# A change to a kernel

A Trainium2 kernel in raw Bass. Each change is traced through the code before it is run; then its result is given, and at the end why.

## The inputs

From the reference program:

~~~python
D_MODEL = 1024
BATCH = 1
SEQ = 256
DEPTH = 2
CTX_LEN = 256
GRID_W = 64
NORM_EPS = 1e-6
ML_HEADS = 4
ML_DK = 256
ML_DV = 256
ML_W = ML_HEADS * ML_DV
ML_CHUNK = 128
DA_HEADS = 8
DA_DH = 64
DA_DV = 2 * DA_DH
DA_QK_W = DA_HEADS * 2 * DA_DH
DA_V_W = DA_HEADS * DA_DV
Q_BLOCK = 128
ROPE_BASE = 10000.0
FN_GROUPS = 4
FN_GC = 256
FN_W = FN_GROUPS * FN_GC
N_BRANCH = 3
D_FF = -(-8 * D_MODEL // (3 * 256)) * 256
IN_SPLITS = (ML_DK * ML_HEADS, ML_DK * ML_HEADS, ML_W, ML_W, 4 * ML_HEADS,
             DA_QK_W, DA_QK_W, DA_V_W, FN_W, N_BRANCH * D_MODEL)
D_IN = sum(IN_SPLITS)
DEPTH_2 = 1
MIX_WIDTH = D_MODEL
HG_WIDTH = MIX_WIDTH // 2
HG_HEADS = 4
HG_DK = HG_WIDTH // HG_HEADS
HG_CHUNK = 64
S5_WIDTH = MIX_WIDTH - HG_WIDTH
S5_GROUP = 16
S5_GROUPS = S5_WIDTH // S5_GROUP
S5_STATE = 64
IN_WIDTH = 4 * HG_WIDTH + S5_WIDTH
PEER_HEADS = 8
PEER_NKEYS = 128
PEER_EXPERTS = PEER_NKEYS * PEER_NKEYS
PEER_TOPK = 16
PEER_QDIM = 256
PEER_HALF = PEER_QDIM // 2
def setup_inputs(seed=0):
    out = dict(first_inputs(seed))
    for name, value in second_inputs(seed + 1).items():
        if name != "x":
            out[name + "_2"] = value
    return out
def setup_inputs(seed=0):
    import zlib
    import numpy as np
    out = dict(_drawn_inputs(seed))
    spreads = {}
    factors = {'norm_g': 4.022,
     'ml_head_g': 8.0,
     'da_lam': 6.959,
     'da_head_g': 8.0,
     'ada_b_2': 5.743,
     'norm_mix_w_2': 8.0,
     'norm_ffn_w_2': 49.148,
     'hg_lower_bounds_2': 8.0,
     'hg_gnorm_w_2': 24.313,
     's5_a_re_2': 64.0,
     's5_a_im_2': 26.696,
     's5_log_dt_2': 31.848,
     's5_b_re_2': 36.52,
     's5_b_im_2': 37.2,
     's5_c_re_2': 38.416,
     's5_c_im_2': 31.856,
     's5_glu_w_2': 6.065,
     's5_glu_b_2': 64.0,
     'final_norm_w_2': 8.389}
    for name, (base, spread) in spreads.items():
        noise = np.random.default_rng([zlib.crc32(name.encode()), seed]).standard_normal(out[name].shape)
        drawn = base * np.exp(spread * noise) if base else spread * noise
        out[name] = __import__('jax').numpy.asarray(drawn.astype(out[name].dtype))
    for name, factor in factors.items():
        out[name] = (out[name] * factor).astype(out[name].dtype)
    return out
~~~

## The kernel

This version passes the check below. Parts that the changes do not touch are left out, as marked.

~~~python
import math
from contextlib import ExitStack, contextmanager
from itertools import chain
import numpy as np
import concourse.bass as bass
from concourse import mybir
F32 = mybir.dt.float32
U32 = mybir.dt.uint32
I32 = mybir.dt.int32
ALU = mybir.AluOpType
ACT = mybir.ActivationFunctionType
AX = mybir.AxisListType
P = 128
D = 1024
KT = D // P
NCTX, NLAT = 256, 256
T = NCTX + NLAT
DEPTH = 2
EPS = 1e-6
CHUNK = 256
SLOTS = 4
BANKS = 8
ML_HEADS, ML_D = 4, 256
DA_HEADS, DA_DH = 8, 64
FN_GROUPS, FN_C = 4, 256
D_FF = -(-8 * D // (3 * 256)) * 256
COL_Q, COL_K, COL_V, COL_O, COL_GATE = 0, 1024, 2048, 3072, 4096
COL_DAQ = COL_GATE + 4 * ML_HEADS
COL_DAK, COL_DAV = COL_DAQ + 1024, COL_DAQ + 2048
COL_FN = COL_DAV + 1024
COL_MERGE = COL_FN + 1024
ML_COLUMNS, DA_COLUMNS, FN_COLUMNS = (COL_K, COL_Q, COL_O, COL_V), (COL_DAQ, COL_DAK, COL_DAV), (COL_FN,)
# ... lines 33 to 36 left out
S5_CHUNKS = NLAT // S5_STEP
PEER_H, PEER_K, PEER_N = 8, 16, 128
PEER_SLOTS = PEER_H * PEER_K
# ... lines 40 to 46 stand in the diff
VEC = {}
def _pack_columns():
    at = 0
    for name, width in (("c", 24), ("b_ada", 2 * 48), ("norm_g", 2 * 2 * KT), ("ml_head_g", 2 * KT), ("da_head_g", 2 * KT),
# ... lines 51 to 66 left out
class Chain:
    def __init__(self, engine, semaphore):
        self.engine, self.semaphore, self.n = engine, semaphore, 0
    def mark(self, instruction):
        instruction.then_inc(self.semaphore, 1)
        self.n += 1
        return self.n
    def wait(self, n=None):
        self.engine.wait_ge(self.semaphore, self.n if n is None else n)
    def __call__(self, instruction):
        self.mark(instruction)
        self.wait()
class Core:
    def __init__(self, nc, ctx):
        self.nc = nc
        def sb(name, shape, dtype=F32):
            return ctx.enter_context(nc.sbuf_tensor(name, shape, dtype))
        self.cst = sb("constants_sb", [P, N_CST])
        self.vec = sb("vectors_sb", [P, N_VEC])
        self.x = sb("stream", [P, KT, T])
        self.h = sb("normed", [P, KT, T])
        self.big = sb("branches", [P, 3 * KT, T])
        self.mg = sb("merged", [P, KT, T])
        self.ring = sb("weight_ring", [P, SLOTS, KT, CHUNK])
# ... lines 91 to 97 stand in the diff
        self.work = sb("work", [P, 15360])
        self.first_product = sb("first_product", [P, 2, NCTX])
        self.psum = ctx.enter_context(nc.psum_tensor("banks", [P, BANKS, 512], F32))
        self.banks = [self.psum[:, i, :] for i in range(BANKS)]
# ... lines 102 to 105 left out
        self.product = sem("product")
        self.drained = sem("drained")
        self.vec_done = sem("vec_done")
        self.act_done = sem("act_done")
        self.pool_done = sem("pool_done")
        self.vec_out = sem("vec_out")
        self.act_out = sem("act_out")
# ... lines 113 to 116 left out
        self.turned = sem("turned")
# ... lines 118 to 120 left out
        self.powers = sem("powers")
        self.ranked = sem("ranked")
        self.copied = sem("copied")
        self.cleared = sem("cleared")
        self.merged = sem("merged")
        self.averaged = sem("averaged")
        self.inverted = sem("inverted")
        self.rooted = sem("rooted")
        self.scaled = sem("scaled")
        self.moved = sem("moved")
        self.carried = sem("carried")
        self.paired = sem("paired")
# ... lines 133 to 155 left out
        self.conditioned = sem("conditioned")
        self.lambdas_loaded = sem("lambdas_loaded")
        self.stream_loaded = [sem(f"stream_loaded{i}") for i in range(2)]
        self.chunk_loaded = [sem(f"chunk_loaded{i}") for i in range(START_TILES * P // CHUNK)]
# ... lines 160 to 247 left out
    def constant(self, name):
        at, width = CST[name]
        return self.cst[:, at:at + width]
    def vector(self, name, lo=0, hi=None):
        at, width = VEC[name]
        return self.vec[:, at + lo:at + (width if hi is None else hi)]
# ... lines 254 to 272 left out
def rows(w):
# ... lines 274 to 277 left out
def fetch(c, engine, loads, wait_free=None):
# ... lines 279 to 286 left out
class Modulation:
    def __init__(self, c, a, parts, rows=(), at=ADA_AT, group=ADA_GROUP, n_rows=3, spare=None):
        self.c, self.a, self.asked = c, a, rows
        self.groups = [(which, t0, min(group, hi - t0), conditions)
                       for which, lo, hi, conditions in parts for t0 in range(lo, hi, group)]
        self.parts = parts
        if rows:
            c.rows_n += 1
        self.turn = c.rows_n
        self.before = c.ada_used_n
# ... lines 297 to 300 left out
        self.rows = c.work[:, at:at + n_rows * D].rearrange("p (a d) -> p a d", d=D)
# ... lines 302 to 309 left out
    def gpsimd(self, pool):
        c = self.c
        if self.asked:
            lo, hi = self.asked
            pool.dma_start(self.rows[:, lo:hi, :], self.a["condition_rows"][lo:hi].partition_broadcast(P)
                           ).then_inc(c.rows_loaded, 16)
        for i, (which, t0, nt, _) in enumerate(self.groups):
            n = self.before + i
            if n >= ADA_SLOTS:
                pool.wait_ge(c.ada_used, n - ADA_SLOTS + 1)
            pool.dma_start(self.slots[n % ADA_SLOTS][:, 0:nt, :], self.a["ada_turned"][which, :, t0:t0 + nt, :]
                           ).then_inc(c.ada_loaded[n % ADA_SLOTS], 16)
    def scalar(self, act):
        c = self.c
        if self.asked:
            lo, hi = self.asked
            act.wait_ge(c.rows_loaded, 16 * self.turn)
            act.activation(self.rows[:, lo:hi, :], self.rows[:, lo:hi, :], ACT.Silu).then_inc(c.rows_ready, 1)
    def vector(self, dve, chain):
        for _ in self.tiles(dve):
            pass
    def tiles(self, dve):
        c = self.c
        dve.wait_ge(c.rows_ready, self.turn)
        n = self.summed
        for i, (which, t0, nt, conditions) in enumerate(self.groups):
# ... lines 336 to 338 left out
            for t in range(nt):
                for condition in conditions:
# ... lines 341 to 344 left out
                    last = dve.tensor_tensor_reduce(out=out, in0=slot[:, t, :], in1=self.rows[:, row, :], scale=1.0,
                                                    scalar=0.0, op0=ALU.mult, op1=ALU.add,
                                                    accum_out=c.mods[which][:, t0 + t, condition:condition + 1])
# ... lines 348 to 350 left out
            dve.sem_inc(c.ada_used, 1)
            if i == len(self.groups) - 1:
                for which, lo, hi, conditions in self.parts:
                    name, base = (("b_ada", 48 * which) if which < 2 else ("ada_b_2", 0))
                    for condition in conditions:
                        out = c.mods[which][:, lo:hi, condition]
                        dve.tensor_tensor(out, out, c.vector(name, base + lo, base + hi), ALU.add).then_inc(c.ada_summed, 1)
# ... lines 358 to 482 stand in the diff
    lo = 0 if full else NCTX
    n = T - lo
    first = lo // NCTX
    tiles = [t for t in range(4) if t * P >= lo]
    streams = range(first, 2)
    H, PAIRS, FG = ML_HEADS, DA_HEADS // 2, FN_GROUPS
    had = list(c.ahead_n)
    def at(lo_, *shape):
        view = c.work[:, lo_:lo_ + math.prod(shape)]
# ... lines 492 to 509 left out
    headg, stats = at(COL_AT + 80, KT), at(COL_AT + 88, 2 * len(tiles), 8)
    assert COL_AT + 88 + 64 < 15360
    eps = at(COL_AT + 152, 1)
    scratch = c.mg[:].rearrange("p k t -> p (k t)")
# ... lines 514 to 519 stand in the diff
    q, k = ([at(HALF * i + which * 2 * T, 2, T) for i in range(2)] for which in range(2))
    v = [at(HALF * i + 4 * T, 4, 2 * P) for i in range(2)]
    rot = at(6 * T, 2, NLAT)
    pr, aw = at(A_AT, 4, T), at(A_AT + 4 * T, 2, T)
    sq, rs = (at(A_AT + (6 + i) * T, T) for i in range(2))
    aT = [c.mg[:, 4 * half:4 * half + 4, :] for half in range(2)]
# ... lines 526 to 550 left out
    def jobs_to_end_of(piece):
        kind, turn, i = pieces[piece]
# ... lines 553 to 557 left out
    def column(piece):
        kind, turn, i = pieces[piece]
# ... lines 560 to 580 left out
    def da_steps():
        for pair in range(PAIRS):
            for number in range(DA_JOBS):
                item = (pair * per_pair + number) if full else (pair * per_pair + number // 2 if number % 2 == 0 else None)
                if pair + 1 < PAIRS:
                    yield item, "da", pair + 1, number
                elif full:
# ... lines 588 to 590 left out
        for extra in range(3):
            yield items + extra, None, 0, 0
    with c.stage() as block:
# ... lines 594 to 599 stand in the diff
            for piece in range(SLOTS, len(pieces)):
                if piece == 6:
                    sp.wait_ge(c.gate_lowered, 1)
                    sp.dma_start(a["rows"][:, 0:2], out_rows[0:H, 0:2]).then_inc(c.gate_stored, 16)
                    sp.wait_ge(c.gate_stored, 16)
                    rows_of(0)
                    rows_of(1)
                if piece in (10, 14):
                    head = piece // 4
                    sp.wait_ge(c.ml_shifted, 8 * (head - 1))
                    rows_of(head)
                sp.wait_ge(c.product, jobs_to_end_of(piece - SLOTS))
                col = column(piece)
                sp.dma_start(c.ring[:, piece % SLOTS], w_in[:, :, col:col + CHUNK]).then_inc(c.loaded[piece % SLOTS], 16)
            fetch(c, sp, following, lambda s: sp.wait_ge(c.product, jobs_to_end_of(len(pieces) - SLOTS + s)))
        @block.tensor
        def _(pe):
# ... lines 617 to 650 left out
            def gate_turn():
                pe.wait_ge(c.gate_lowered, 1)
                pe.wait_ge(c.gate_raised, 1)
                for x, source in enumerate((g, e)):
                    for d in range(2):
                        for j in range(4):
                            col = 32 * x + (4 * d + j) * H
# ... lines 658 to 712 left out
                    last = pe.matmul(proj_bank(tile)[:, half * NLAT:(half + 1) * NLAT], c.constant("turn"),
                                     x[pair % 2][:, half, NCTX:T], start=True, stop=True)
# ... lines 715 to 728 left out
            def turn(i):
                if not 0 <= i < items:
                    return
                pe.wait_ge(c.da_mixed, i + 1)
                pe.wait_ge(c.da_spread, i)
                summed = len([x for x in range(i) if ends_half(x - 2)])
                if summed:
                    pe.wait_ge(c.da_averaged, summed)
                for j in range(keys(i) // P):
                    last = pe.transpose(c.banks[4][:, j * P:(j + 1) * P], aw[:, i % 2, j * P:(j + 1) * P], c.constant("ident"))
                last.then_inc(c.da_turned, 1)
# ... lines 740 to 833 left out
        @block.scalar
        def _(act):
            def gate_inputs():
                act.wait_ge(c.gate_product, 1)
                for j in range(4):
                    act.activation(gates[0:H, j, :], c.banks[0][32 * j:32 * j + H, :], ACT.Identity,
                                   bias=c.vector("gate_b", layer, layer + 1)[32 * j:32 * j + H]).then_inc(c.gate_in, 1)
            def gate_logs():
                act.wait_ge(c.gate_folded, 1)
# ... lines 843 to 848 stand in the diff
            def open_gate(head, half):
                tile = head * ML_JOBS + 4 + half
                act.wait_ge(c.product, tile + 1)
                if head >= 2:
                    act.wait_ge(c.ml_placed, (head - 1) * len(tiles))
                act.activation(ml_o[head % 2][:, half, lo:T], proj_bank(tile)[:, lo:T], ACT.Sigmoid).then_inc(c.opened, 1)
            def raise_(head, j):
                for d in range(2):
                    a0, a1 = reach(d, j)
                    act.wait_ge(c.ml_shifted, 8 * head + 2 * j + d + 1)
                    act.activation(A[d][:, j, a0:a1], A[d][:, j, a0:a1], ACT.Exp).then_inc(c.ml_raised, 1)
# ... lines 860 to 865 left out
            def ml_level(head, x):
# ... lines 867 to 870 left out
                act.activation(hs[done % 2], hs[done % 2], ACT.Copy, scale=stat[:, done % 2, 6:7]).then_inc(c.ml_leveled, 1)
            def powers(i):
# ... lines 873 to 875 left out
                for x in range(2):
                    u = (2 * i + x) % 4
                    act.activation(pr[:, u, 0:keys(i)], c.banks[u][:, 0:keys(i)], ACT.Exp, bias=stats[:, i % per_pair, x:x + 1],
                                   scale=DA_DH ** -0.5, accum_out=stats[:, i % per_pair, 2 + x:3 + x]).then_inc(c.da_exp, 1)
            def spread(i):
                pair, half, t = place_of(i)
                act.wait_ge(c.da_turned, i + 1)
                act.activation(aT[half][:, 0:keys(i) // P, t * P:(t + 1) * P],
                               c.banks[4][:, 0:keys(i)].rearrange("p (j t) -> p j t", t=P), ACT.Copy).then_inc(c.da_spread, 1)
            def square(i):
                act.wait_ge(c.da_out, i // per_half + 1)
                act.activation(sq[:, lo:T], c.banks[5][:, 0:n], ACT.Square).then_inc(c.da_squared, 1)
            def root(i):
# ... lines 889 to 891 left out
                act.activation(rs[:, lo:T], c.banks[4][:, 0:n], ACT.Ln, scale=1.0 / P, bias=eps).then_inc(c.da_averaged, 1)
                act.wait_ge(c.da_averaged, i // per_half + 1)
                act.activation(rs[:, lo:T], rs[:, lo:T], ACT.Exp, scale=-0.5).then_inc(c.da_rooted, 1)
            def fn_spread(group):
                for x, s in enumerate(streams):
                    act.wait_ge(c.fn_turned, len(streams) * group + x + 1)
# ... lines 898 to 900 left out
                    turned = c.banks[2 * (group % 2) + s].rearrange("p (h n) -> p h n", h=2)
                    act.activation(by_part[group % 2][:, :, 0, s, :], turned[:, :, 0:EVEN], ACT.Copy).then_inc(c.fn_spread, 1)
                    act.activation(by_part[group % 2][:, :, 1, s, 1:ODD + 1], turned[:, :, EVEN:FN_C], ACT.Copy).then_inc(c.fn_spread, 1)
            def fn_lift(group):
                act.wait_ge(c.fn_even, group + 1)
# ... lines 906 to 911 stand in the diff
            open_gate(0, 0)
            open_gate(0, 1)
            for head in range(H):
                for step in range(ML_JOBS):
                    if step < 4:
                        raise_(head, step)
                    if head + 1 < H and step in (5, 6):
                        open_gate(head + 1, step - 5)
                    x = step - OUT_STEP - 1
                    if 0 <= x < len(tiles):
# ... lines 922 to 941 left out
        @block.vector
        def _(dve):
            chain = Chain(dve, c.vec_done)
            def gate_apart():
                dve.memset(wg_apart, 0.0).then_inc(c.gate_cleared, 1)
                dve.wait_ge(c.gate_cleared, 1)
# ... lines 948 to 953 stand in the diff
                for d in range(2):
                    f = gates[0:H, 2 * d + 1, :]
                    chain(dve.tensor_scalar(e[0:H, d], f, -1.0, None, ALU.mult))
                    chain(dve.tensor_tensor(e[0:H, d], e[0:H, d], f, ALU.min))
                dve.sem_inc(c.gate_folded, 1)
            def gate_sums():
                dve.wait_ge(c.gate_logged, 2)
                for d in range(2):
                    chain(dve.scalar_tensor_tensor(logf[0:H, d], gates[0:H, 2 * d + 1, :], 0.0, e[0:H, d], ALU.min, ALU.subtract))
                ones = c.constant("ones")[0:H, 0:1]
# ... lines 964 to 970 left out
            def gate_maxima():
# ... lines 972 to 978 left out
                dve.sem_inc(c.gate_lowered, 1)
            def gate_columns():
# ... lines 981 to 983 left out
                dve.sem_inc(c.gate_copied, 1)
            def ml_copy(head, number):
# ... lines 986 to 991 left out
                elif number < 4:
                    dve.tensor_copy(ml_q[buf][:, number - 2, lo:T], proj_bank(tile)[:, lo:T]).then_inc(c.copied, 1)
                else:
                    dve.tensor_copy(ml_v[buf][:, number - 6, 0:ML_D], proj_bank(tile)[:, 0:ML_D]).then_inc(c.copied, 1)
            def shift(head, j):
                if j == 0:
                    dve.wait_ge(c.ml_rows[head % 2], 16 * (head // 2 + 1))
                    if head:
                        dve.wait_ge(c.ml_out, head * len(tiles))
# ... lines 1001 to 1004 left out
            def mix(head, j):
# ... lines 1006 to 1010 left out
                chain.wait()
# ... lines 1012 to 1017 left out
            def join(head, x):
                done, t = head * len(tiles) + x, tiles[x]
                its, out = stat[:, done % 2], hs[done % 2]
                both = [c.banks[2 + 2 * (done % 2) + d] for d in range(2)]
# ... lines 1022 to 1063 left out
            def rope(pair, which, x):
# ... lines 1065 to 1068 left out
                dve.tensor_tensor(rot[:, 1], proj_bank(tile)[:, NLAT:2 * NLAT], c.constant("sin"), ALU.mult).then_inc(c.copied, 1)
# ... lines 1070 to 1072 left out
                chain.wait()
                for half in range(2):
                    chain.mark(dve.tensor_tensor(x[:, half, NCTX:T], x[:, half, NCTX:T], rot[:, half], ALU.add))
                chain.wait()
                if which == TURN_K:
                    dve.sem_inc(c.da_roped, 1)
            def maxima(i):
# ... lines 1080 to 1083 left out
                dve.tensor_scalar(its[:, 0:2], its[:, 6:8], -(DA_DH ** -0.5), None, ALU.mult).then_inc(c.da_max, 1)
            def combine(i):
# ... lines 1086 to 1093 left out
                dve.scalar_tensor_tensor(aw[:, i % 2, 0:w], p0, its[:, 4:5], p1, ALU.mult, ALU.subtract).then_inc(c.da_mixed, 1)
            def scale(i):
# ... lines 1096 to 1105 left out
            def fn_place(group):
# ... lines 1107 to 1111 left out
                inner = slice(1, ODD + 1)
                ahead, back = slice(0, EVEN), slice(NLAT - 1, EVEN - 1, -1)
# ... lines 1114 to 1117 left out
                dve.scalar_tensor_tensor(high[:, :, back], x[:, :, inner], plus, y[:, :, inner], ALU.mult, ALU.subtract
                                         ).then_inc(c.fn_placed, 1)
                dve.wait_ge(c.fn_placed, 4 * (group + 1))
                dve.tensor_copy(high[0:1, :, back], high[0:1, :, inner])
# ... lines 1122 to 1128 stand in the diff
                    gate_sums()
                if number == 4:
                    gate_maxima()
# ... lines 1132 to 1179 left out
class Spread:
    def __init__(self, modulations):
        self.modulations = modulations
    def gpsimd(self, pool):
        for its in self.modulations:
            its.gpsimd(pool)
    def scalar(self, act):
        for its in self.modulations:
            its.scalar(act)
    def tiles(self, dve):
        for its in self.modulations:
            yield from its.tiles(dve)
def tail_of_all(c, a, w_in, besides, following):
    parts = [(0, NCTX, 0), (NCTX, T, 1)]
    wide = len(parts)
    mod, mod_next = c.mods[0], c.mods[1]
    weight_sums = c.work[:, 0:4096].rearrange("p (b s k m) -> p b s k m", b=2, s=4, k=KT // 2)
    token_sums = c.work[:, SUMS_AT:SUMS_AT + 4096].rearrange("p (s k t) -> p s k t", s=4, k=KT // 2)
    GATE_AT = SUMS_AT + 4096
    gates = [c.work[:, GATE_AT + i * 2 * T:GATE_AT + (i + 1) * 2 * T] for i in range(2)]
    mean, rstd = (c.work[:, GATE_AT + i * T:GATE_AT + (i + 1) * T] for i in range(2))
# ... lines 1201 to 1209 left out
    WAVE = 6
# ... lines 1211 to 1217 left out
    for kind, i, chunk in merges:
# ... lines 1219 to 1227 left out
    W_UP = W_OUT + NC
# ... lines 1229 to 1246 left out
        kind, i, _ = folded[n]
# ... lines 1248 to 1251 left out
        kind, i, chunk = folded[n]
# ... lines 1253 to 1263 left out
    with c.stage() as block:
        @block.sync
        def _(sp):
            down = [(s, chunk, cut) for s, (chunk, _, _) in enumerate(down_steps) for cut in range(len(cuts))]
            def chunk_of(weight, col0, chunk, k0=0, nk=KT):
                return weight[:, k0:k0 + nk, col0 + chunk * CHUNK:col0 + (chunk + 1) * CHUNK]
            def wait_used(n):
                if n < NC:
                    sp.wait_ge(c.product, 2 * (n + 1))
                elif n < W_OUT:
                    sp.wait_ge(c.folded_product, 4 * (n - NC + 1))
                elif n < W_UP:
                    sp.wait_ge(c.product, P_OUT + 2 * (step_of(out_steps, n - W_OUT, wide - 1) + 1))
                elif n < W_UP + WAVE // 2:
                    sp.wait_ge(c.product, P_UP + 2 * (n - W_UP + 1))
                elif n < W_DOWN:
                    sp.wait_ge(c.folded_product, 4 * (n - weight_of(len(merges)) + len(merges) + 1))
                else:
                    s, _, cut = down[n - W_DOWN]
                    if cut == len(cuts) - 1:
                        sp.wait_ge(c.product, P_DOWN + 2 * (s + 1))
                    else:
                        sp.wait_ge(c.slot_used, s * (len(cuts) - 1) + cut + 1)
            sources = [chunk_of(w_in, COL_MERGE + i * D, chunk) if kind == "gate" else chunk_of(branch_w[i], 0, chunk)
                       for kind, i, chunk in merges]
            sources += [chunk_of(w_out, 0, chunk) for chunk in range(NC)] + [chunk_of(w_up, 0, chunk) for chunk in range(NF)]
            sources += [chunk_of(w_down, 0, chunk, *cuts[cut]) for _, chunk, cut in down]
            for n, source in enumerate(sources, NC):
                if n >= SLOTS:
                    wait_used(n - SLOTS)
                sp.dma_start(c.ring[:, n % SLOTS, 0:source.shape[1], :], source).then_inc(c.loaded[n % SLOTS], 16)
            n_all = NC + len(sources)
            fetch(c, sp, following, lambda s: wait_used(max(n for n in range(n_all) if n % SLOTS == s)))
        @block.tensor
        def _(pe):
# ... lines 1299 to 1363 left out
            held = {}
# ... lines 1365 to 1380 left out
            held = [weights(W_UP + chunk) for chunk in range(WAVE // 2)]
# ... lines 1382 to 1416 left out
        def _(dve):
            chain = Chain(dve, c.vec_done)
            conditioning = besides.tiles(dve)
            def condition(n_tiles):
# ... lines 1421 to 1496 left out
            def scale(p, done):
# ... lines 1498 to 1607 left out
        def _(pool):
            besides.gpsimd(pool)
def latent_tail(c, a, w_in, besides, following):
    layer = 1
    mod, mod_next = c.mods[1], c.mods[2]
    lat = slice(NCTX, T)
    gate, = c.carve((KT, T))
    mean, rstd, both = (c.work[:, i * T:(i + 1) * T] for i in range(3))
# ... lines 1616 to 1622 left out
    WAVE = 6
# ... lines 1624 to 1634 left out
    def chunk_of(weight, col0, chunk, k0=0, nk=KT):
        return weight[:, k0:k0 + nk, col0 + chunk * CHUNK:col0 + (chunk + 1) * CHUNK]
    with c.stage() as block:
# ... lines 1638 to 1677 left out
        def _(pe):
# ... lines 1679 to 1742 left out
            held = [weights() for _ in range(WAVE // 2)]
# ... lines 1744 to 1776 left out
        def _(dve):
# ... lines 1778 to 1783 left out
            def scale(done, by):
# ... lines 1785 to 1810 left out
            for j in range(NF):
                dve.wait_ge(c.cleared, 3 * KT + j + 1)
                dve.wait_ge(c.product, P_UP + NF + j + 1)
                out = ffn[:, j, lat]
                dve.tensor_tensor(out, bank(B_UP + NF + j)[:, 0:NLAT], out, ALU.mult).then_inc(c.drained, 1)
# ... lines 1816 to 1826 left out
            dve.tensor_tensor(both[:, lat], both[:, lat], mean[:, lat], ALU.mult).then_inc(c.inverted, 1)
            scale(2, both)
        @block.scalar
        def _(act):
            def shift(first, of, tile, which):
                for k in range(KT):
                    act.wait_ge(c.scaled, first + k + 1)
                    out = c.h[:, k, lat]
                    act.activation(out, out, ACT.Identity, bias=of[:, tile + k, which:which + 1]).then_inc(c.moved, 1)
            for i in range(3):
                besides[i].scalar(act)
                for t in range(KT):
                    if i == 1:
                        act.wait_ge(c.drained, t + 1)
                    elif i == 2:
                        act.wait_ge(c.merged, t + 1)
                    act.wait_ge(c.product, 2 * KT * i + t + 1)
                    act.activation(gate[:, t, lat], bank(t)[:, 0:NLAT], ACT.Sigmoid).then_inc(c.cleared, 1)
            for t in range(KT):
                act.wait_ge(c.drained, D_OUT + t + 1)
                act.activation(c.h[:, t, lat], c.x[:, t, lat], ACT.Square).then_inc(c.squared, 1)
            act.wait_ge(c.inverted, 1)
            act.activation(rstd[:, lat], mean[:, lat], ACT.Sqrt).then_inc(c.rooted, 1)
            shift(0, mod, 3 * KT, 1)
            besides[3].scalar(act)
            for j in range(NF):
                act.wait_ge(c.product, P_UP + j + 1)
                act.activation(ffn[:, j, lat], bank(B_UP + j)[:, 0:NLAT], ACT.Silu).then_inc(c.cleared, 1)
            for t in range(KT):
                act.wait_ge(c.drained, D_DOWN + t + 1)
                its = c.x[:, t, lat]
                act.activation(c.h[:, t, lat], its, ACT.Square).then_inc(c.squared, 1)
                act.activation(c.mg[:, t, lat], its, ACT.Square, scale=c.vector("final_g", t, t + 1)).then_inc(c.squared, 1)
            act.wait_ge(c.inverted, 2)
            act.activation(both[:, lat], both[:, lat], ACT.Sqrt).then_inc(c.rooted, 1)
            act.activation(mean[:, lat], mean[:, lat], ACT.Sqrt).then_inc(c.rooted, 1)
            shift(KT, mod_next, 0, 0)
        @block.gpsimd
        def _(pool):
            for i in range(4):
                if i == 3:
                    pool.wait_ge(c.merged, 2 * KT)
                besides[i].gpsimd(pool)
# ... lines 1870 to 1877 stand in the diff
    besides = [TablePart(s5.outputs, s5.load), TablePart(s5.rows),
               TablePart(lambda dve, chain: (s5.tables(dve, chain), s5.inputs(dve, chain))),
               Modulation(c, a, [(2, 0, 48, one)], rows=(2, 3), at=3 * T)]
    for layer in range(DEPTH):
        c.mod = c.mods[layer]
# ... lines 1883 to 1889 stand in the diff
                 head_loads(rows(a["w_in_2"][0]), (4 * HG_W, 4 * HG_W + CHUNK, HG_W, HG_W + CHUNK), 0))
        if full:
            tail_of_all(c, a, w_in, between, after)
        else:
            latent_tail(c, a, w_in, besides, after)
class S5Weights:
# ... lines 1896 to 1905 left out
        self.wide = [c.work[:, at + i * 512:at + (i + 1) * 512] for i in range(18)]
        self.scratch = [c.work[:, at + i * 1024:at + (i + 1) * 1024] for i in range(2)]
# ... lines 1908 to 1922 left out
        for part in parts:
# ... lines 1924 to 2008 left out
    def rows(self, dve, chain):
# ... lines 2010 to 2040 left out
        for _ in range(2):
# ... lines 2042 to 2063 left out
    def scalar(self, act):
        pass
    def gpsimd(self, pool):
        if self.load:
            self.load(pool)
def mixer(c, a, s5, following):
    w_in, glu, w_out = rows(a["w_in_2"][0]), rows(a["s5_glu_w_2"][0]), rows(a["w_out_2"][0])
# ... lines 2071 to 2075 left out
    def flat(at, n):
# ... lines 2077 to 2098 left out
    mean, rstd = flat(0, NLAT), flat(NLAT, NLAT)
# ... lines 2100 to 2105 left out
        part = slice(32 * strip, 32 * strip + 32)
# ... lines 2107 to 2116 left out
        def _(sp):
            sp.dma_start(bt, a["s5_bt"].rearrange("r p i n -> p r i n")).then_inc(c.side_loaded, 16)
            loads = ([w_in[:, :, col + s * CHUNK:col + (s + 1) * CHUNK] for col in (0, 2 * HG_W, 3 * HG_W) for s in range(2)]
                     + [glu[:, :, s * CHUNK:(s + 1) * CHUNK] for s in range(2)]
                     + [w_out[:, :, s * CHUNK:(s + 1) * CHUNK] for s in range(D // CHUNK)])
            for i, source in enumerate(loads, SLOTS):
                sp.wait_ge(c.product, FREED[i - SLOTS])
                sp.dma_start(c.ring[:, i % SLOTS, 0:source.shape[1], :], source).then_inc(c.loaded[i % SLOTS], 16)
            fetch(c, sp, following, lambda s: sp.wait_ge(c.out_product, 2 * s + 2))
        @block.gpsimd
        def _(pool):
            pool.wait_ge(c.scored, HALF - R + 1)
            pool.memset(at, 0.0).then_inc(c.at_cleared, 1)
            pool.wait_ge(c.powers, 4)
            for tile in range(4):
                pool.wait_ge(c.merged, tile + 1)
                pool.tensor_tensor(out_s5[:, tile], y[:, tile], gate[:, tile], ALU.mult).then_inc(c.gated, 1)
# ... lines 2134 to 2371 left out
                chain.mark(dve.scalar_tensor_tensor(its, c.constant("ident"), c.vector("s5_d", quarter, quarter + 1), its,
                                                    ALU.mult, ALU.add))
# ... lines 2374 to 2503 left out
def peer(c, a, out_rows):
    H, K, S = PEER_H, PEER_K, PEER_SLOTS
# ... lines 2506 to 2536 left out
    class Search:
        def __init__(self, dve, unit):
            self.dve, self.unit, self.n = dve, unit, IN_SEARCH * unit + IN_HALVES
        def mark(self, instruction):
            instruction.then_inc(c.searched, 1)
            self.n += 1
            return self.n
        def wait(self, n=None):
            self.dve.wait_ge(c.searched, self.n if n is None else n)
# ... lines 2546 to 2624 left out
    with c.stage() as block:
        units = [(u, u // H) for u in range(2 * H)]
        @block.gpsimd
        def _(pool):
            for e in range(2 * H * K):
                if e % K == 0:
                    pool.wait_ge(c.ranked, e // K + 1)
                if e >= R:
                    pool.wait_ge(c.product, e - R + 1)
                elif e >= R // 2:
                    pool.wait_ge(c.queried, e - R // 2 + 1)
                pool.indirect_dma_start(
                    out=fetched[e % R], out_offset=None, in_=a["experts"],
                    in_offset=bass.IndirectOffsetOnAxis(ap=experts_u[:, e:e + 1], axis=0)
                ).then_inc(c.gathered[e % R], 16)
        @block.vector
        def _(dve):
            def body(u, t):
                parts = [iter(())] * 2
# ... lines 2644 to 2662 left out
            def ending(t):
# ... lines 2664 to 2679 left out
                def scaled():
# ... lines 2681 to 2835 left out
        def _(sp):
            sp.dma_start(keys, a["keys"]).then_inc(c.side_loaded, 16)
            for i, head in enumerate(PEER_LATE):
                sp.dma_start(late_slots[i], wq[:, :, head * CHUNK:(head + 1) * CHUNK]).then_inc(c.late_loaded[i], 16)
            for t in range(2):
                sp.wait_ge(c.copied, 6 * t + 6)
                sp.dma_start(out_rows[t * P:(t + 1) * P, :], tokens[:, t, :]).then_inc(c.stored, 16)
            sp.wait_ge(c.stored, 32)
def second_block(c, a, s5, out):
    c.mod = c.mods[2]
# ... lines 2846 to 2885 left out
def pack_constants():
# ... lines 2887 to 2895 left out
    turn = np.zeros((P, P))
# ... lines 2897 to 2903 left out
    r, col = np.repeat(np.arange(NLAT // 64, dtype=np.float32), 64), np.tile(np.arange(64, dtype=np.float32), NLAT // 64)
# ... lines 2905 to 2925 left out
def pack_inputs(x):
# ... lines 2927 to 2935 left out
    wide = np.stack([x["w_ada"][0], x["w_ada"][1], x["ada_w_2"][0]])
# ... lines 2937 to 2942 left out
    for part, (bn, cn) in enumerate((("s5_b_re_2", "s5_c_re_2"), ("s5_b_im_2", "s5_c_im_2"))):
# ... lines 2944 to 2956 left out
def kernel(**inputs):
# ... lines 2958 to 2962 left out
    a["rows"] = nc.dram_tensor("rows", (ML_HEADS, 4, T), F32, kind="Internal").ap()
# ... lines 2964 to 2968 left out
~~~

## The check

Each version is built for the chip and then run in the instruction-level simulator with its race detector on. The run must end, and the outputs must be finite and agree with the reference within bounds. A version can fail by a data race, a semaphore race, a deadlock, NaN or inf, wrong values, a read of memory that it has not written, or a refusal by the build. The simulator fills memory that was never written with NaN and refuses most reads of bytes that still belong to an earlier tile.

## Change 1, to the kernel above

~~~diff
--- before.py
+++ after.py
@@ -40,7 +40,7 @@
 PEER_RING = 8
 PEER_EARLY, PEER_LATE, PEER_ROWS_UNIT = (0, 1, 2, 3), (4, 5, 6, 7), 5
 ADA_FIRST = 2 * KT
-START_TILES = 10
+START_TILES = ADA_FIRST
 ADA_SLOTS, ADA_GROUP = 2, 3
 ADA_AT = KT * T
 SUMS_AT, SPARE_AT, ADA_BESIDE_AT = 4096, 10240, 11264
@@ -91,7 +91,6 @@
         self.mods = [sb(f"modulation{i}", [P, 48, 2]) for i in range(3)]
         self.mod = self.mods[0]
         self.modA = sb("norm_scales", [P, 2, KT])
-        self.cond = sb("condition", [P, 3, KT])
         self.lam = sb("lambda", [P, 16])
         self.s5_kept = sb("s5_kept", [P, 3, S5_TILES])
         self.hg_bounds = sb("hg_bounds", [P, 6, 4])
@@ -358,125 +357,131 @@
                         n += 1
                 dve.wait_ge(c.ada_summed, n)
             yield
-def start(c, a, parts, following):
+def start(c, a, following):
     conditions, streams = (0, 1), ((0, NCTX), (NCTX, T))
-    PE_TILES = START_TILES
-    chunks = PE_TILES * P // CHUNK
+    chunks = START_TILES * P // CHUNK
+    tiles = CHUNK // P
     flat = c.big[:].rearrange("p k t -> p (k t)")
-    held = [flat[:, i * KT * CHUNK:(i + 1) * KT * CHUNK].rearrange("p (k n) -> p k n", k=KT) for i in range(chunks)]
-    scratch, lambdas = c.work[:, 0:DA_DH], c.work[:, DA_DH:DA_DH + 2 * 4 * DA_DH]
+    held = [flat[:, i * KT * CHUNK:(i + 1) * KT * CHUNK].rearrange("p (k n) -> p k n", k=KT) for i in range(6)]
+    held += [c.mg[:, 4 * i:4 * i + 4, :].rearrange("p k t -> p (k t)").rearrange("p (k n) -> p k n", k=KT) for i in range(2)]
+    wide = c.work[:, 0:KT * 32].rearrange("p (k m) -> p k m", k=KT)
+    pick = c.work[:, 512:514]
     mean, rstd = c.work[:, 1024:1024 + T], c.work[:, 1536:1536 + T]
-    rows_out = c.work[:, 2048:2048 + PE_TILES * P]
+    partial = c.work[:, 2048:2048 + chunks * CHUNK].rearrange("p (i n) -> p i n", i=chunks)
     early = CST["upper"][0]
-    MEAN, LAMBDAS, MOD = 1, 2, 3
-    BY_ACT = 6
+    PICK, MEAN, SCALES = 1, 2, 3
+    BY_ACT = 7
+    def turned_bank(tile):
+        return c.banks[5 if tile >= KT else 6]
+    first_tile = [((chunks // 2 + i) % chunks) * tiles for i in range(chunks)]
     with c.stage() as block:
         @block.sync
         def _(sp):
             sp.dma_start(c.vec[:], a["vectors"]).then_inc(c.side_loaded, 16)
             sp.dma_start(c.cst[:, 0:early], a["constants"][:, 0:early]).then_inc(c.side_loaded, 16)
-            sp.dma_start(held[0], a["w_ada_first"][0]).then_inc(c.chunk_loaded[0], 16)
             for half in range(2):
                 part = slice(half * KT // 2, (half + 1) * KT // 2)
                 sp.dma_start(c.x[:, part], a["residual"][:, part]).then_inc(c.stream_loaded[half], 16)
-            sp.dma_start(lambdas, a["lambdas"]).then_inc(c.lambdas_loaded, 16)
-            for i in range(1, chunks):
-                sp.dma_start(held[i], a["w_ada_first"][i]).then_inc(c.chunk_loaded[i], 16)
+            for i in range(chunks):
+                sp.dma_start(held[i], a["w_ada_first"][first_tile[i] // tiles]).then_inc(c.chunk_loaded[i], 16)
             fetch(c, sp, following[0:1])
             sp.dma_start(c.cst[:, early:], a["constants"][:, early:]).then_inc(c.constants_loaded, 16)
             for s in range(1, SLOTS):
                 sp.dma_start(c.ring[:, s], following[s]).then_inc(c.ahead[s], 16)
                 c.ahead_n[s] += 1
-        @block.gpsimd
-        def _(pool):
-            for part in parts:
-                part.gpsimd(pool)
         @block.tensor
         def _(pe):
-            pe.wait_ge(c.conditioned, 1)
-            def chunk(i):
-                pe.wait_ge(c.chunk_loaded[i], 16)
-                for k in range(KT):
-                    last = pe.matmul(c.banks[i][0:2, 0:CHUNK], c.cond[:, 0:2, k], held[i][:, k, :], start=k == 0, stop=k == KT - 1)
-                last.then_inc(c.product, 1)
-            chunk(0)
             pe.wait_ge(c.side_loaded, 32)
             for k in range(KT):
                 pe.wait_ge(c.squared, k + 1)
                 last = pe.matmul(c.banks[7][:], c.constant("ones"), c.h[:, k, :], start=k == 0, stop=k == KT - 1)
             last.then_inc(c.pe_out, 1)
-            for i in range(1, chunks):
+            def chunk(i):
+                pe.wait_ge(c.chunk_loaded[i], 16)
+                if i >= 4:
+                    pe.wait_ge(c.drained, i - 3)
+                for step in range(2):
+                    for group in range(4):
+                        last = pe.matmul(c.banks[i % 4][32 * group:32 * group + 32, 0:CHUNK], wide[:, 2 * group + step, :],
+                                         held[i][:, 2 * group + step, :], start=step == 0, stop=step == 1)
+                last.then_inc(c.product, 1)
+            def turn(i):
+                pe.wait_ge(c.drained, i + 1)
+                for j in range(tiles):
+                    tile = first_tile[i] + j
+                    last = pe.matmul(turned_bank(tile)[:, tile * 2:(tile + 1) * 2], partial[:, i, j * P:(j + 1) * P], pick,
+                                     start=True, stop=True)
+                last.then_inc(c.turned, 1)
+            pe.wait_ge(c.conditioned, 1)
+            pe.wait_ge(c.vec_out, PICK)
+            for i in range(chunks):
                 chunk(i)
-            for tile in range(PE_TILES):
-                if tile % 2 == 0:
-                    pe.wait_ge(c.drained, tile // 2 + 1)
-                last = pe.transpose(c.banks[6][:, tile * 2:(tile + 1) * 2], rows_out[0:2, tile * P:(tile + 1) * P],
-                                    c.constant("ident")[0:2, 0:2])
-            last.then_inc(c.turned, 1)
+                if i:
+                    turn(i - 1)
+            turn(chunks - 1)
         @block.scalar
         def _(act):
             act.wait_ge(c.side_loaded, 32)
-            act.activation(c.cond[:], c.vector("c").rearrange("p (a k) -> p a k", a=3), ACT.Silu).then_inc(c.conditioned, 1)
-            parts[0].scalar(act)
+            act.wait_ge(c.cleared, 1)
+            act.activation(wide[:, :, 0:2].rearrange("p k a -> p a k"), c.vector("c", 0, 2 * KT).rearrange("p (a k) -> p a k", a=2),
+                           ACT.Silu).then_inc(c.conditioned, 1)
             for k in range(KT):
                 act.wait_ge(c.stream_loaded[k // (KT // 2)], 16)
                 act.activation(c.h[:, k, :], c.x[:, k, :], ACT.Square).then_inc(c.squared, 1)
+            def copy(i):
+                act.wait_ge(c.product, i + 1)
+                act.activation(partial[:, i, :], c.banks[i % 4][:, 0:CHUNK], ACT.Copy).then_inc(c.drained, 1)
+            for i in range(chunks // 2):
+                copy(i)
             act.wait_ge(c.vec_out, MEAN)
             act.activation(rstd, mean, ACT.Sqrt).then_inc(c.rooted, 1)
-            for i in range(chunks):
-                act.wait_ge(c.product, i + 1)
-                act.activation(rows_out[0:2, i * CHUNK:(i + 1) * CHUNK], c.banks[i][0:2, 0:CHUNK], ACT.Copy).then_inc(c.drained, 1)
-            act.wait_ge(c.vec_out, LAMBDAS)
-            act.activation(c.lam[:, 8:12], c.lam[:, 0:4], ACT.Exp).then_inc(c.act_out, 1)
-            act.wait_ge(c.vec_out, MOD)
-            for k in range(BY_ACT):
-                part = c.h[:, k, slice(*streams[0])]
-                act.activation(part, part, ACT.Identity, bias=c.mod[:, k, 0:1], scale=c.modA[:, 0, k:k + 1])
+            for i in range(chunks // 2, chunks):
+                copy(i)
+            for n in range(BY_ACT):
+                k, condition = n // 2, n % 2
+                act.wait_ge(c.merged, condition + 1)
+                act.wait_ge(c.scaled, n + 1)
+                part = c.h[:, k, slice(*streams[condition])]
+                act.activation(part, part, ACT.Identity, bias=c.mod[:, k, condition:condition + 1])
         @block.vector
         def _(dve):
             chain = Chain(dve, c.vec_done)
+            dve.memset(wide, 0.0).then_inc(c.cleared, 1)
             dve.wait_ge(c.side_loaded, 32)
-            parts[0].vector(dve, chain)
+            groups = c.constant("ident").rearrange("p (g m) -> p m g", m=32)
+            chain(dve.tensor_reduce(pick, groups[:, 0:2, :], AX.X, ALU.add))
+            dve.sem_inc(c.vec_out, 1)
             dve.wait_ge(c.pe_out, 1)
             chain(dve.tensor_scalar(mean, c.banks[7][:], 1.0 / D, EPS, ALU.mult, ALU.add))
             chain(dve.reciprocal(mean, mean))
             dve.sem_inc(c.vec_out, 1)
-            dve.wait_ge(c.lambdas_loaded, 16)
-            lq = lambdas.rearrange("p (l a d) -> p l a d", l=DEPTH, a=4)
-            for layer in range(DEPTH):
-                for pair in range(2):
-                    col = 2 * layer + pair
-                    chain(dve.tensor_tensor(scratch, lq[:, layer, 2 * pair, :], lq[:, layer, 2 * pair + 1, :], ALU.mult))
-                    chain(dve.reduce_sum(c.lam[:, col:col + 1], scratch, AX.X))
-            dve.sem_inc(c.vec_out, 1)
-            parts[1].vector(dve, chain)
-            dve.wait_ge(c.rooted, 1)
-            for k in range(KT):
-                chain.mark(dve.tensor_tensor(c.h[:, k, :], c.x[:, k, :], rstd, ALU.mult))
-            chain.wait()
-            dve.wait_ge(c.act_out, 1)
-            for layer in range(DEPTH):
-                init = 0.8 - 0.6 * math.exp(-0.3 * layer)
-                e = c.lam[:, 8 + 2 * layer:10 + 2 * layer]
-                chain(dve.tensor_tensor(c.lam[:, 12 + layer:13 + layer], e[:, 0:1], e[:, 1:2], ALU.subtract))
-                chain(dve.tensor_scalar(c.lam[:, 14 + layer:15 + layer], c.lam[:, 12 + layer:13 + layer], init, None, ALU.add))
-            dve.wait_ge(c.turned, 1)
-            turned = c.banks[6][:, 0:2 * PE_TILES].rearrange("p (t a) -> p t a", a=2)
+            def turned(lo, condition):
+                return turned_bank(lo)[:, 2 * lo:2 * lo + 2 * KT].rearrange("p (t a) -> p t a", a=2)[:, :, condition]
+            dve.wait_ge(c.turned, chunks // 2)
             for condition in conditions:
-                chain.mark(dve.tensor_tensor(c.mod[:, 0:PE_TILES, condition], turned[:, :, condition], c.vector("b_ada", 0, PE_TILES),
-                                             ALU.add))
+                chain.mark(dve.tensor_tensor(c.mod[:, KT:2 * KT, condition], turned(KT, condition),
+                                             c.vector("b_ada", KT, 2 * KT), ALU.add))
             chain.wait()
             for condition in conditions:
                 chain.mark(dve.scalar_tensor_tensor(c.modA[:, condition, :], c.mod[:, KT:2 * KT, condition], 1.0,
                                                     c.vector("norm_g", 0, KT), ALU.add, ALU.mult))
             chain.wait()
-            dve.sem_inc(c.vec_out, 1)
+            dve.wait_ge(c.rooted, 1)
             for k in range(KT):
                 for condition in conditions:
-                    if condition == 0 and k < BY_ACT:
-                        continue
-                    part = c.h[:, k, slice(*streams[condition])]
-                    dve.tensor_scalar(part, part, c.modA[:, condition, k:k + 1], c.mod[:, k, condition:condition + 1], ALU.mult, ALU.add)
+                    part = slice(*streams[condition])
+                    dve.scalar_tensor_tensor(c.h[:, k, part], c.x[:, k, part], c.modA[:, condition, k:k + 1], rstd[:, part],
+                                             ALU.mult, ALU.mult).then_inc(c.scaled, 1)
+            dve.wait_ge(c.turned, chunks)
+            for condition in conditions:
+                dve.tensor_tensor(c.mod[:, 0:KT, condition], turned(0, condition), c.vector("b_ada", 0, KT), ALU.add
+                                  ).then_inc(c.merged, 1)
+            dve.wait_ge(c.merged, 2)
+            dve.wait_ge(c.scaled, 2 * KT)
+            for n in range(BY_ACT, 2 * KT):
+                k, condition = n // 2, n % 2
+                part = c.h[:, k, slice(*streams[condition])]
+                dve.tensor_scalar(part, part, c.mod[:, k, condition:condition + 1], None, ALU.add)
 def head_loads(w_in, columns, turn):
     return [w_in[:, :, bass.ds(turn * CHUNK + col, CHUNK)] for col in columns]
 def branches(c, a, layer, w_in, full, following):
@@ -514,6 +519,8 @@
     wg = scratch[:, 0:KT * 16].rearrange("p (k x) -> p k x", k=KT)
     wg_apart = scratch[:, KT * 16:KT * 16 + KT * P].rearrange("p (k x) -> p k x", k=KT)
     gates = scratch[:, KT * 16 + KT * P:KT * 16 + KT * P + 4 * T].rearrange("p (a t) -> p a t", a=4)
+    LAM_AT = KT * 16 + KT * P + 4 * T
+    lambdas, lambda_products = scratch[:, LAM_AT:LAM_AT + 8 * DA_DH], scratch[:, LAM_AT + 8 * DA_DH:LAM_AT + 12 * DA_DH]
     b, g, m = (at(A_AT + i * 2 * T, 2, T) for i in range(3))
     out_rows = at(HALF, 4, T)
     logf, e = out_rows[:, 0:2], out_rows[:, 2:4]
@@ -594,6 +601,8 @@
         @block.sync
         def _(sp):
             sp.dma_start(wg, w_in[:, :, COL_GATE:COL_GATE + 16]).then_inc(c.gate_loaded, 16)
+            if full:
+                sp.dma_start(lambdas, a["lambdas"]).then_inc(c.lambdas_loaded, 16)
             def rows_of(head):
                 sp.dma_start(bc[head % 2], a["rows"][head, 0:2].rearrange("a t -> (a t)").partition_broadcast(P)
                              ).then_inc(c.ml_rows[head % 2], 16)
@@ -843,6 +852,9 @@
                 act.activation(e[0:H], e[0:H], ACT.Exp).then_inc(c.gate_logged, 1)
                 act.wait_ge(c.gate_logged, 1)
                 act.activation(e[0:H], e[0:H], ACT.Ln, bias=1.0).then_inc(c.gate_logged, 1)
+            def lambda_powers():
+                act.wait_ge(c.paired, 4)
+                act.activation(c.lam[:, 8:12], c.lam[:, 0:4], ACT.Exp).then_inc(c.powers, 1)
             def gate_floor():
                 act.wait_ge(c.gate_lowered, 1)
                 act.activation(e[0:H], m[0:H], ACT.Exp, scale=-1.0).then_inc(c.gate_raised, 1)
@@ -906,6 +918,8 @@
                 if group >= 2:
                     act.wait_ge(c.fn_placed, 4 * (group - 1))
                 act.activation(lifted[group % 2][:, used], c.banks[6 - 2 * (group % 2)][:, used], ACT.Copy).then_inc(c.fn_lifted, 1)
+            if full:
+                lambda_powers()
             gate_inputs()
             gate_logs()
             gate_floor()
@@ -948,6 +962,22 @@
                 dve.wait_ge(c.gate_loaded, 16)
                 apart = wg_apart.rearrange("p k (j x) -> p k j x", j=4)[:, :, :, 0:H]
                 dve.tensor_copy(apart, wg.rearrange("p k (j x) -> p k j x", j=4)).then_inc(c.gate_apart, 1)
+            def lambda_sums():
+                dve.wait_ge(c.lambdas_loaded, 16)
+                lq = lambdas.rearrange("p (l a d) -> p l a d", l=DEPTH, a=4)
+                products = lambda_products.rearrange("p (i d) -> p i d", i=4)
+                for i in range(4):
+                    chain.mark(dve.tensor_tensor(products[:, i], lq[:, i // 2, 2 * (i % 2), :], lq[:, i // 2, 2 * (i % 2) + 1, :], ALU.mult))
+                chain.wait()
+                for i in range(4):
+                    dve.reduce_sum(c.lam[:, i:i + 1], products[:, i], AX.X).then_inc(c.paired, 1)
+            def lambda_differences():
+                dve.wait_ge(c.powers, 1)
+                for i in range(DEPTH):
+                    init = 0.8 - 0.6 * math.exp(-0.3 * i)
+                    e_ = c.lam[:, 8 + 2 * i:10 + 2 * i]
+                    chain(dve.tensor_tensor(c.lam[:, 12 + i:13 + i], e_[:, 0:1], e_[:, 1:2], ALU.subtract))
+                    chain(dve.tensor_scalar(c.lam[:, 14 + i:15 + i], c.lam[:, 12 + i:13 + i], init, None, ALU.add))
             def gate_fold():
                 dve.wait_ge(c.constants_loaded, 16)
                 dve.wait_ge(c.gate_in, 4)
@@ -1122,7 +1152,11 @@
             gate_apart()
             chain(dve.memset(eps, EPS))
             chain(dve.tensor_scalar(headg, c.vector("da_head_g", layer * KT, (layer + 1) * KT), keep, None, ALU.mult))
+            if full:
+                lambda_sums()
             for number in range(ML_JOBS):
+                if number == 1 and full:
+                    lambda_differences()
                 if number == 2:
                     gate_fold()
                 if number == 3:
@@ -1870,8 +1904,6 @@
 def first_block(c, a, s5):
     both, one = (0, 1), (0,)
     c.mod = c.mods[0]
-    at_start = [Modulation(c, a, [(0, START_TILES, START_TILES + ADA_GROUP, both)], rows=(0, 2)),
-                Modulation(c, a, [(0, START_TILES + ADA_GROUP, ADA_FIRST, both)])]
     room = dict(at=ADA_BESIDE_AT, group=1, n_rows=2, spare=c.work[:, SPARE_AT:SPARE_AT + D])
     between = Spread([Modulation(c, a, [(0, ADA_FIRST, 32, both)], rows=(0, 2), **room), Modulation(c, a, [(0, 32, 48, both)], **room),
                       Modulation(c, a, [(1, 0, ADA_FIRST, both)], **room), Modulation(c, a, [(1, ADA_FIRST, 48, (1,))], **room)])
@@ -1883,7 +1915,7 @@
         full = layer < DEPTH - 1
         w_in = rows(a["w_in"][layer])
         if layer == 0:
-            start(c, a, at_start, head_loads(w_in, ML_COLUMNS, 0))
+            start(c, a, head_loads(w_in, ML_COLUMNS, 0))
         merge_first = first_loads(rows(a["w_br_ml"][0]), 0, D // CHUNK) if full else first_loads(w_in, COL_MERGE, D // CHUNK)
         branches(c, a, layer, w_in, full, merge_first)
         after = (head_loads(rows(a["w_in"][layer + 1]), ML_COLUMNS, 0) if full else
~~~

### Trace

1. The hunks, in order.
 - `START_TILES` goes from 10 to `ADA_FIRST` = 16.
 - `self.cond` is removed.
 - `start` loses `parts`. It gains `wide`, `pick` and `partial` in `c.work`, eight `held` chunks in `c.big` and `c.mg`, PSUM banks 0-3, 5, 6 and 7, and new uses of `cleared`, `drained`, `turned`, `scaled`, `merged` and `vec_out`.
 - `branches` gains `lambdas` and `lambda_products` in `c.mg`, a DMA, `lambda_sums`, `lambda_powers` and `lambda_differences`, with `lambdas_loaded`, `paired` and `powers`.
 - `first_block` loses `at_start`.

2. Sizes. `chunks` = 16*128/256 = 8 and `tiles` = 2. `c.big` holds 24*512 = 12288 columns, exactly six chunks of 8*256 = 2048. `c.mg` holds 4096, the last two. In `c.work`: `wide` is 0:256, `pick` 512:514, `mean` 1024:1536, `rstd` 1536:2048 and `partial` 2048:4096. None overlap. `chunk_loaded` is sized by the same expression, so it has 8 semaphores. `first_tile` is 8, 10, 12, 14, 0, 2, 4, 6, so `w_ada_first` is indexed 4..7 and then 0..3. Its packing is left out; the index range agrees with the new `START_TILES`.

3. Who writes `wide` before the PE reads it? The vector engine runs `dve.memset(wide, 0.0).then_inc(c.cleared, 1)`; the scalar engine waits `c.cleared` 1 and writes columns 0:2 with Silu, incrementing `conditioned`; the PE waits `conditioned` 1. All 32 columns are therefore written and ordered. The Silu input is `c.vector("c", 0, 2 * KT)` as `p a k`, the same two conditions that `c.cond[:, 0:2, k]` held.

4. `pick`: `ident` viewed as `p m g` with m=32, sliced to m = 0, 1 and summed over g, gives 1 where p % 32 equals a. The chain waits before `sem_inc(c.vec_out, 1)`, and the PE waits `vec_out` 1. `ident` lies in the early constants only if packed before `upper`; the removed transpose also read `ident` in this stage with only `side_loaded` as guard, and the removed code was checked, so its position is established.

5. Chunk matmuls. For i=0, step 0, groups 0..3 write partitions 0, 32, 64 and 96 of bank 0 with `start=True`; step 1 accumulates. Does one group's start clear another's bits? The Trainium skill's PSUM page limits the clear to the bank times the quadrants written, so four quadrants are four independent groups. M = 32 fills each quadrant, so no stale inactive partition is read. Start partitions 0/32/64/96 are legal column tiles by the TensorE page, and all four matmuls use the same full row range, so the row-tile collision does not apply. K blocks 2*group+step cover 0..7 once.

6. Bank reuse. `copy(i)` reads bank i%4 after `product` i+1; the increment is on the last matmul, and matmuls complete in program order. Chunk 4 waits `drained` 1 and chunk 7 waits `drained` 4, so each bank's preceding copy is done. The rows of `partial` other than 32g+0 and 32g+1 are finite zeros, since the other columns of `wide` are zero.

7. Turns. `turn(i)` waits `drained` i+1, then computes partial-block transposed times `pick`: out[m, a] sums rows 32g+a over g, which is the full contraction. Chunks 0..3 place tiles 8..15 at columns 16:32 of bank 5; chunks 4..7 place tiles 0..7 at columns 0:16 of bank 6. Repeated `start=True` clears bits, not the earlier data, and the columns are disjoint. The vector engine waits `turned` 4 before reading bank 5, when the PE has left it for bank 6, and waits `turned` 8 before bank 6. No collision arises; bank 7 has one reader after `pe_out`.

8. Is there a cycle? The scalar engine does Silu, eight squares, copies 0..3, waits MEAN = 2, roots, then copies 4..7. MEAN needs `pe_out`, which needs only the squares. The PE at chunk 4 needs `drained` 1, and turn 3 needs `drained` 4, all from copies before the MEAN wait. The vector engine's `turned` 4 and `rooted` 1 follow. `merged` then needs `turned` 8, for which copies 4..7 precede the scalar engine's `merged` wait. It terminates.

9. Normalisation. Could `c.h` be overwritten while squares are still being summed? The vector engine has waited `pe_out`, which follows all eight reads. It writes x*modA*rstd with `scaled` counting n+1 for n = 2k+condition. The scalar engine's n=0 waits `merged` 1 and `scaled` 1; n=3 is k=1, condition 1, waits 2 and 4; n=6 is k=3, condition 0, waits 1 and 7. The vector engine takes n=7..15 after `merged` 2 and `scaled` 16. The regions are disjoint and complete. The value is x*rstd*(1+scale)*g + shift, as before.

10. Lambdas in `c.mg`. `LAM_AT` = 128+1024+2048 = 3200; lambdas occupy 3200:3712 and products 3712:3968, inside 4096 and past `gates`. The DMA follows the start stage's PE reads of the `c.mg` chunks. Is that ordered? The last writes of `c.h` in `start` carry no increment in either version, yet the next stage's matmuls consume that tile, so the stage boundary must order the engines; its code is left out.

11. Lambda order. `lambda_sums` waits `lambdas_loaded` 16, marks four products, waits, then four reductions raise `paired` to 4. Column i equals 2*layer+pair as before. The scalar engine waits 4, writes `c.lam[:, 8:12]` and raises `powers` to 1; the vector engine waits 1 before the differences. Does the scalar engine's first wait block anything the vector engine needs? Before that point the vector engine does `gate_apart`, `eps` and `headg`, which need DMAs only. Between the sums and `number == 1` stands job 0, whose printed kin wait on the PE's projections, not on the scalar engine. No cycle shows.

12. Reuse of the bytes: `aT` in `c.mg` is written by the scalar engine after its own `paired` 4 wait, which follows every read of the lambdas and products. Other uses of columns 3200:3968 in omitted lines cannot be excluded. Neither can other uses of `paired` and `powers` in this stage. Across stages, `product`, `merged` and `scaled` also restart from absolute low counts, so a reset at the boundary is implied.

13. Removed waits. `at_start` took one row turn and some `ada_used` counts; `turn` and `before` are read from running totals, so `between` simply starts earlier. Tiles 0..15 of `mods[0]` are now all written by `start`, and `between` begins at `ADA_FIRST` = 16. Every removed `parts` wait went with its producer. The printed lines show no remaining reader of `c.cond`.

14. Weighing. No fault was found. The riskiest accesses are the four-quadrant matmuls, closed by the per-quadrant zero region and the single ordered `product` increment, and the lambda bytes in `c.mg`, closed by `act.wait_ge(c.paired, 4)` against `aT`. The residue is omitted users of that region or of the two semaphores, and the builder's handling of an output at partition 96. The forecast is a pass.

Verdict before the run: it passes the check (chance of passing: 83 in 100).

### Result

The version passed the check. It also gave the right result on a Trainium2 chip.

## Why change 1 passed

A near version failed with a data race:

~~~text
PsumBankConflict: PSUM bank conflict (core 0): PE WRITE(banks) and the earlier DVE READ(banks) both use PSUM bank 6, partitions 0-31, and nothing orders them: the earlier instruction is DVE instruction #6 and engine PE is only synchronized with DVE instructions through #4.
Prior Instruction I-265 : DVE TensorTensor out=[dt.float32@modulation0_set+17:[[96, 128], [2, 8]]] in=[dt.float32@banks_set+3089:[[4096, 128], [2, 8]], dt.float32@vectors_sb_set+32:[[331, 128], [1, 8]]] op=AluOpType.add  update:S[vec_done]++1
[cut]
~~~

From that version to this one:

~~~diff
--- before.py
+++ after.py
@@ -372,4 +372,6 @@
     PICK, MEAN, SCALES = 1, 2, 3
     BY_ACT = 7
+    def turned_bank(tile):
+        return c.banks[5 if tile >= KT else 6]
     first_tile = [((chunks // 2 + i) % chunks) * tiles for i in range(chunks)]
     with c.stage() as block:
@@ -408,5 +410,5 @@
                 for j in range(tiles):
                     tile = first_tile[i] + j
-                    last = pe.matmul(c.banks[6][:, tile * 2:(tile + 1) * 2], partial[:, i, j * P:(j + 1) * P], pick,
+                    last = pe.matmul(turned_bank(tile)[:, tile * 2:(tile + 1) * 2], partial[:, i, j * P:(j + 1) * P], pick,
                                      start=True, stop=True)
                 last.then_inc(c.turned, 1)
@@ -415,7 +417,5 @@
             for i in range(chunks):
                 chunk(i)
-                if i in (chunks // 2, chunks - 1):
-                    turn(i - 1)
-                elif i:
+                if i:
                     turn(i - 1)
             turn(chunks - 1)
@@ -456,8 +456,9 @@
             chain(dve.reciprocal(mean, mean))
             dve.sem_inc(c.vec_out, 1)
-            turned = c.banks[6][:, 0:2 * START_TILES].rearrange("p (t a) -> p t a", a=2)
+            def turned(lo, condition):
+                return turned_bank(lo)[:, 2 * lo:2 * lo + 2 * KT].rearrange("p (t a) -> p t a", a=2)[:, :, condition]
             dve.wait_ge(c.turned, chunks // 2)
             for condition in conditions:
-                chain.mark(dve.tensor_tensor(c.mod[:, KT:2 * KT, condition], turned[:, KT:2 * KT, condition],
+                chain.mark(dve.tensor_tensor(c.mod[:, KT:2 * KT, condition], turned(KT, condition),
                                              c.vector("b_ada", KT, 2 * KT), ALU.add))
             chain.wait()
@@ -474,5 +475,5 @@
             dve.wait_ge(c.turned, chunks)
             for condition in conditions:
-                dve.tensor_tensor(c.mod[:, 0:KT, condition], turned[:, 0:KT, condition], c.vector("b_ada", 0, KT), ALU.add
+                dve.tensor_tensor(c.mod[:, 0:KT, condition], turned(0, condition), c.vector("b_ada", 0, KT), ALU.add
                                   ).then_inc(c.merged, 1)
             dve.wait_ge(c.merged, 2)
~~~

The weak place is the vector engine reading the first four chunks' turned columns while the PE is still turning later chunks. `dve.wait_ge(c.turned, chunks // 2)` orders that read after turns 0 to 3 only; nothing makes turns 4 to 7 wait for the read. What keeps it right is `return c.banks[5 if tile >= KT else 6]`: tiles 8 to 15 come first and go to bank 5, tiles 0 to 7 go to bank 6. When the vector engine reads bank 5, the PE writes only bank 6 and banks 1 to 3, for chunk 4 in bank 0 comes before turn 3. Bank 6 is read after `dve.wait_ge(c.turned, chunks)`.

The near version used `c.banks[6][:, tile * 2:(tile + 1) * 2]` for every tile. Its message names a vector TensorTensor from `banks_set+3089`: 3089 = 6*512 + 17, so bank 6, tile 8, condition 1. The PE write is unprinted, but in this stage only `turn` writes bank 6, and the wait on `turned` puts turns 0 to 3 before the read, so it is a matmul of a later turn. The columns were disjoint, yet the checker reports the pair. The deciding rule is in the message and in the Trainium skill's PSUM page: two engines on one bank and quadrant must be ordered, whatever the columns.

The trace in hindsight. The forecast was right. Step 7 decided it: "The vector engine waits `turned` 4 before reading bank 5, when the PE has left it for bank 6". Its counts hold: four turns fill columns 16:32 of bank 5, four fill 0:16 of bank 6. Step 14 ranked other accesses as riskiest, though the split banks were the place that broke nearby.

The printed lines contradict none of its steps. Step 10: "The last writes of `c.h` in `start` carry no increment in either version" holds: `.then_inc(c.scaled, 1)` marks the multiplies, but the final shifts, which are the last writes, lack one. Step 13: "`at_start` took one row turn and some `ada_used` counts" holds.

Steps 10 to 12 rested on left-out stage code and users of `paired`, `powers` and `c.mg`; the pass settles them for the simulator, and the chip gave the right result.

To carry over. When a change lets one engine read part of a PSUM bank while the PE keeps producing other columns, check that the later matmuls go to another bank or quadrant or wait for the read; disjoint columns of one bank and quadrant are not enough.
